# A change to a kernel

A Trainium2 kernel in raw Bass. Each change is traced through the code before it is run; then its result is given, and at the end why.

## The inputs

From the reference program:

~~~python
D_MODEL = 1024
BATCH = 1
SEQ = 256
DEPTH = 2
N_A_LAYERS = DEPTH // 2
N_B_LAYERS = DEPTH - N_A_LAYERS
EPS = 1e-6
PLE_DIM = 256
D_FF = ((8 * D_MODEL // 3 + 255) // 256) * 256
A_KEY_DIM = 128
A_HEADS = D_MODEL // A_KEY_DIM
A_VAL_DIM = D_MODEL // A_HEADS
A_WIDTH = A_HEADS * A_KEY_DIM
A_CHUNK = 64
B_HEADS = 16
B_NOPE = 128
B_ROPE = 64
B_VDIM = 128
B_Q_LORA = 512
B_KV_LORA = 256
Q_BLOCK = 128
ROPE_THETA = 10000.0
CHUNK = 64
NORM_EPS = 1e-6
SB_HEADS = 8
SB_HEAD_DIM = 64
SB_WIDTH = SB_HEADS * SB_HEAD_DIM
POOL_WINDOWS = (2, 4, 8, 16)
POOL_GROUPS = len(POOL_WINDOWS)
POOL_WIDTH = D_MODEL - SB_WIDTH
POOL_GROUP_DIM = POOL_WIDTH // POOL_GROUPS
EVEN_IN_WIDTH = 3 * SB_WIDTH + POOL_WIDTH
EVEN_MIX_WIDTH = SB_WIDTH + POOL_WIDTH
GLA_HEADS = 4
GLA_KEY_WIDTH = D_MODEL // 2
GLA_VALUE_WIDTH = D_MODEL
GLA_KEY_DIM = GLA_KEY_WIDTH // GLA_HEADS
GLA_VALUE_DIM = GLA_VALUE_WIDTH // GLA_HEADS
GLA_GATE_RANK = 16
GLA_TAU = 16.0
FFN_HIDDEN = 2816
CONV_WIDTH = 3
def setup_inputs(seed=0):
    out = dict(first_inputs(seed))
    for name, value in second_inputs(seed + 1).items():
        if name != "x":
            out[name + "_2"] = value
    return out
def setup_inputs(seed=0):
    import zlib
    import numpy as np
    out = dict(_drawn_inputs(seed))
    spreads = {}
    factors = {'a_out_gain': 3.8,
     'kv_norm_in': 8.0,
     'kv_latent_norm': 8.0,
     'b_q_norm': 8.0,
     'mix_norm_even_2': 3.008,
     'sb_q_gain_2': 8.0,
     'sb_k_gain_2': 8.0,
     'mix_norm_odd_2': 3.156,
     'gla_b_a_2': 8.0,
     'gla_o_gain_2': 6.632,
     'ffn_norm_2': 2.941,
     'ffn_conv_b_2': 5.959}
    for name, (base, spread) in spreads.items():
        noise = np.random.default_rng([zlib.crc32(name.encode()), seed]).standard_normal(out[name].shape)
        drawn = base * np.exp(spread * noise) if base else spread * noise
        out[name] = __import__('jax').numpy.asarray(drawn.astype(out[name].dtype))
    for name, factor in factors.items():
        out[name] = (out[name] * factor).astype(out[name].dtype)
    return out
~~~

## The kernel

This version passes the check below. Parts that the changes do not touch are left out, as marked.

~~~python
import numpy as np
from contextlib import ExitStack
import concourse.bass as bass
from concourse import mybir
F32 = mybir.dt.float32
F32R = mybir.dt.float32r
I32 = mybir.dt.int32
ALU = mybir.AluOpType
ACT = mybir.ActivationFunctionType
AX = mybir.AxisListType
P = 128
SEQ = 256
# ... lines 13 to 16 left out
NJ = FF // 256
# ... lines 18 to 39 left out
def segments(phases):
    segs = {}
    def add(name, n, per, T, tiles):
        segs[name] = Segment(name, n, per, T, tiles)
    def ffn(name, w_in, w_out):
        def up(j):
            return [(w_in, k, half * FF + (2 * j + n) * P) for half in range(2) for k in range(KD) for n in range(2)]
# ... lines 47 to 49 left out
        add(name + ".first", 1, *opening, lambda i: up(0))
        add(name + ".loop", NJ - 1, 3, 16, lambda i: up(i + 1) + down(i))
        add(name + ".last", 1, 1, 16, lambda i: down(NJ - 1))
    def mixer(name, n, proj, out, first, loop, last, opening=None):
        add(name + ".proj0", 1, *first, lambda i: (opening or proj)(0))
        add(name + ".proj1", 1, *first, lambda i: proj(1))
        add(name + ".loop", n - 2, *loop, lambda i: proj(i + 2) + out(i))
        add(name + ".out0", 1, *last, lambda i: out(n - 2))
        add(name + ".out1", 1, *last, lambda i: out(n - 1))
# ... lines 59 to 75 left out
    for ph in phases:
        kind, name = ph[0], ph[1]
        if kind in ("ffn", "conv"):
# ... lines 79 to 82 left out
        elif kind == "ple":
            add(name, 4, 3, 7, lambda i, w=ph[2]: [(f"ple_w_gate.{w}", k, (2 * i + n) * P) for k in range(KD) for n in range(2)]
                + [(f"ple_w_in.{w}", k, (2 * i + n) * P) for k in range(2) for n in range(2)])
        elif kind == "kv":
            add(name, 1, 3, 8, lambda i: [("kv_w_down", k, c) for k in range(KD) for c in (0, P, (256, 256))])
        elif kind == "dq":
            add(name, 1, 3, 11, lambda i: [("b_w_dq", k, n * P) for k in range(KD) for n in range(4)])
# ... lines 90 to 92 left out
        elif kind == "even":
            mixer(name, SB_PAIRS, even_proj,
                  lambda p: [("w_out_even_2", p + 4 * half, n * P) for half in range(2) for n in range(KD)],
                  (2, 16), (3, 16), (1, 16))
        elif kind == "odd":
            add(name + ".low", 1, 1, 8, lambda i: [("w_in_odd_2", k, ("pad16", 3072)) for k in range(KD)])
# ... lines 99 to 106 left out
PHASES = [
# ... lines 108 to 111 left out
    ("even", "even"), ("conv", "conv0", "ffn_w_up_2.0", "ffn_w_down_2.0"),
    ("odd", "odd"), ("conv", "conv1", "ffn_w_up_2.1", "ffn_w_down_2.1"),
]
NORM_OF = {"ffn0": ("norm_gains", 0), "hgrn": ("norm_gains", 8), "ffn1": ("norm_gains", 16), "ple0": ("norm_gains", 24),
# ... lines 116 to 118 left out
PARAMS = {}
for _name, _cols in (("norm_gains", 64), ("kv_norm_in", 8), ("kv_latent_norm", 2), ("b_q_norm", 4), ("final_norm", 8),
                     ("a_lb_logits", 16), ("a_out_gain", 1), ("mix_norm_even_2", 8), ("sb_q_gain_2", 1),
                     ("sb_k_gain_2", 1), ("pool_scale_2", 4), ("mix_norm_odd_2", 8), ("gla_b_a_2", 4),
                     ("gla_o_gain_2", 2), ("ffn_norm_2", 16), ("conv", 2 * 44 * 4)):
    PARAMS[_name] = (sum(c for _, c in PARAMS.values()), _cols)
N_PARAMS = sum(c for _, c in PARAMS.values())
CONSTS = {}
# ... lines 127 to 133 left out
def build(nc, weights, xT, pT, positions, params, pool_w, w_a2, consts, level_mask, out, phases=PHASES):
# ... lines 135 to 140 left out
    ffn_index = {ph[1]: n for n, ph in enumerate([q for q in phases if q[0] in ("ffn", "conv")])}
    ple_index = {ph[1]: n for n, ph in enumerate([q for q in phases if q[0] == "ple"])}
    conv_index = {ph[1]: n for n, ph in enumerate([q for q in phases if q[0] == "conv"])}
    acc_index = {ph[1]: n for n, ph in enumerate([q for q in phases if q[0] in ("ffn", "conv", "hgrn", "mla", "even", "odd")])}
    angles_in = phases[0][1] if phases[0][0] == "ffn" else None
    tables_from = 1 if angles_in else 0
    with ExitStack() as ctx:
        sems = {}
        def S(name):
            if name not in sems:
                sems[name] = ctx.enter_context(nc.semaphore(name))
            return sems[name]
        def sb(name, shape, dt=F32):
            return ctx.enter_context(nc.sbuf_tensor(name, shape, dt))
        def need(eng, name, value):
            if type(value) is int and value <= 0:
                return
            eng.wait_ge(S(name), value)
# ... lines 159 to 171 left out
        h_hi = sb("h_hi", [P, 2, SEQ], F32R)
        h_lo = sb("h_lo", [P, 2, SEQ], F32R)
        h_val = sb("h_val", [P, 2, SEQ])
# ... lines 175 to 177 left out
        work = sb("work", [P, 10880])
# ... lines 179 to 193 left out
        wk = ctx.enter_context(nc.psum_tensor("wk", [P, 4, 512], F32))
        def const(name, a=0, b=None):
            c0, n = CONSTS[name]
            return cst[:, c0 + a:c0 + (n if b is None else b)]
        def param(name, col=0, n=1):
            c0 = PARAMS[name][0]
            if type(col) is int:
                return par[:, c0 + col:c0 + col + n]
            return par[:, bass.ds(col + c0, n)]
# ... lines 203 to 212 left out
        def round_unit(act, seg, i, k):
            slot, turn = stream_at(seg, i, k)
            act.wait_ge(S(f"raw_landed{slot}"), turn * 16 + 16)
            need(act, "unit_used", seg.unit(i, k) - SLOTS + 1)
            nc.scalar.activation(w_hi[slot][:, 0:seg.T * P], raw[slot][:, 0:seg.T * P], ACT.Copy).then_inc(S("hi_ready"), 1)
# ... lines 218 to 256 left out
        def out_tiles(n_k):
            return [channel_tile(acc[:, n // 2, n % 2 * SEQ:n % 2 * SEQ + SEQ], h_hi[:, k, :], h_lo[:, k, :])
# ... lines 259 to 264 left out
        def pe_clear_acc(pe, name):
            pe.wait_ge(S("zero_ready"), 1)
            need(pe, "acc_read", 4 * acc_index[name])
            for b in range(4):
                nc.tensor.matmul(acc[:, b, :], zero[:, 0:P], zero[:, :], start=True, stop=False, skip_group_check=True)
        def dve_add_acc(v, name, factor, last_seg):
            def update(b):
# ... lines 272 to 275 left out
                ins = nc.vector.scalar_tensor_tensor(x[:, 2 * b:2 * b + 2, :], acc[:, b, :].rearrange("p (n t) -> p n t", n=2),
                                                     factor, x[:, 2 * b:2 * b + 2, :], ALU.mult, ALU.add)
                ins.then_inc(S("acc_read"), 1)
            return update
        def x_after(eng, n, pairs):
# ... lines 281 to 285 left out
            else:
                need(eng, "acc_read", 4 * acc_index[writers[-1][1]] + pairs)
        def x_ready(eng, name, pairs):
            x_after(eng, [ph[1] for ph in phases].index(name), pairs)
        def act_norm(act, name):
            nn = norm_index[name]
            gain, col = NORM_OF[name]
# ... lines 293 to 296 left out
            for k in range(KD):
                x_ready(act, name, k // 2 + 1)
                act_free_xhi(act, name)
                scale = both_gains[:, k:k + 1] if behind_final(name) else param(gain, col + k)
                nc.scalar.activation(x_hi[:, k, :], x[:, k, :], ACT.Copy, scale=scale).then_inc(S("xg_hi"), 1)
# ... lines 302 to 309 left out
            outputs = before[0] in ("ffn", "conv", "hgrn", "mla", "even", "odd")
            own = [s for s in segs.values() if s.name.split(".")[0] == before[1]]
            soon = phases[at][0] not in ("ffn", "conv")
# ... lines 313 to 324 left out
        fin_squares = work[:, 0:KD * SEQ].rearrange("p (k t) -> p k t", k=KD)
        fin_sum, fin_ln, fin_ln_2, fin_r1, fin_r1_sq, fin_ms, fin_r2 = (work[:, 8704 + ROWS * n:8704 + ROWS * n + ROWS] for n in range(7))
# ... lines 327 to 348 left out
        def dve_final(v):
            for k in range(KD):
                nc.vector.scalar_tensor_tensor(x[:, k, :], x[:, k, :], param("final_norm", k), fin_r1[:, 0:SEQ],
                                               ALU.mult, ALU.mult).then_inc(S("x_normed"), 1)
            v.wait_ge(S("x_normed"), KD)
        def act_free_xhi(act, name):
            u = x_free[name]
            need(act, "unit_used", u)
        def act_squares(act, name):
# ... lines 358 to 360 left out
            elif behind_final(name):
                need(act, "sumsq", nn - 1)
                for k in range(KD):
                    last = nc.scalar.activation(tmp[:, k, :], x[:, k, :], ACT.Square, scale=param("final_norm", k))
                last.then_inc(S("squares"), 1)
            else:
                need(act, "sumsq", nn)
# ... lines 368 to 383 left out
        def dve_norm(v, name, update=None):
            nn = norm_index[name]
            gain, col = NORM_OF[name]
# ... lines 387 to 389 left out
            for k in range(KD):
# ... lines 391 to 395 left out
                v.wait_ge(S("xg_hi"), xg_base[name] + k + 1)
                scale = both_gains[:, k:k + 1] if behind_final(name) else param(gain, col + k)
                nc.vector.scalar_tensor_tensor(x_lo[:, k, :], x[:, k, :], scale, x_hi[:, k, :].bitcast(F32),
                                               ALU.mult, ALU.subtract).then_inc(S("xg_lo"), 1)
            if behind_final(name):
                dve_sumsq(v, "final")
            dve_sumsq(v, name)
        def dve_sumsq(v, name):
            nn = norm_index[name]
            v.wait_ge(S("squares"), nn + 1)
            if name == "final":
                squares = fin_squares
            else:
                squares = tmp[:, :, :]
                need(v, "mean", nn - 1 if behind_final(name) else nn)
            nc.vector.tensor_reduce(norm_sum(name)[0], squares.rearrange("p k t -> p t k"), AX.X, ALU.add).then_inc(S("sumsq"), 1)
        def pe_mean(pe, name):
            if behind_final(name):
                pe_mean(pe, "final")
            nn = norm_index[name]
            total, bank = norm_sum(name)
            if nn == 0:
                pe.wait_ge(S("consts_landed"), 16)
            pe.wait_ge(S("sumsq"), nn + 1)
            nc.tensor.matmul(wk[:, bank, 0:SEQ], const("mean1024"), total, start=True, stop=True, skip_group_check=True)
            for b in range(TB):
                last = nc.tensor.matmul(wk[:, bank, SEQ + 2 * b:SEQ + 2 * b + 2], total[:, b * P:b * P + P], const("mean1024", 0, 2),
                                        start=False, stop=True, skip_group_check=True)
            last.then_inc(S("mean"), 1)
        def x_lo_ready(pe, name, k):
            pe.wait_ge(S("xg_lo"), xg_base[name] + k + 1)
        xg_base, x_free, n = {}, {}, 0
        proj_end = 0
        for ph in phases:
            name = ph[1]
            if name in norm_index:
                xg_base[name] = n
                x_free[name] = proj_end
                if ph[0] != "final":
                    n += KD
            if ph[0] != "final":
                own = [s for s in segs.values() if s.name.split(".")[0] == name]
                if ph[0] != "mla":
                    behind = {"ffn": 1, "conv": 1, "hgrn": 2, "even": 2, "odd": 2}.get(ph[0], 0)
                    proj_end = own[-1].base + own[-1].n * own[-1].per if not behind else own[-behind].base
        def ffn_segs(name):
            return segs[name + ".first"], segs[name + ".loop"], segs[name + ".last"]
        def pe_ffn(pe, name):
            first, loop, last = ffn_segs(name)
            n0 = ffn_index[name] * NJ
            def up(seg, i, j, opening=False):
                for half in range(2):
                    need(pe, "up_read", 2 * (n0 + j) - 1 + half)
                    hs = []
                    for k in range(KD):
                        for n in range(2):
                            hs.append(channel_tile(wk[:, half, n * SEQ:n * SEQ + SEQ], x_hi[:, k, :], x_lo[:, k, :],
                                                   start=(k == 0 and n == 0)))
                    if opening and half == 0:
                        for k in range(KD):
                            x_lo_ready(pe, name, k)
                            use_tiles(pe, seg, i, 2 * k, hs[2 * k:2 * k + 2])
                    elif opening:
                        use_tiles(pe, seg, i, 16, hs[:8])
                        pe_mean(pe, name)
                        use_tiles(pe, seg, i, 24, hs[8:])
                    else:
                        use_tiles(pe, seg, i, 16 * half, hs)
            up(first, 0, 0, opening=True)
            pe_clear_acc(pe, name)
            with pe.Fori(0, NJ - 1) as j:
                up(loop, j, j + 1)
                pe.wait_ge(S("h_lo_ready"), 2 * j + (2 * n0 + 1))
                use_tiles(pe, loop, j, 32, out_tiles(2)[:KD], "half_out_used", 39)
                pe.wait_ge(S("h_lo_ready"), 2 * j + (2 * n0 + 2))
                use_tiles(pe, loop, j, 40, out_tiles(2)[KD:])
            pe.wait_ge(S("h_lo_ready"), 2 * (n0 + NJ) - 1)
            use_tiles(pe, last, 0, 0, out_tiles(2)[:KD])
            pe.wait_ge(S("h_lo_ready"), 2 * (n0 + NJ))
            last_outputs(pe, last, 2)
# ... lines 476 to 482 stand in the diff
            c0 = conv_index[name] * NJ if conv else 0
            def group(j):
                if conv:
# ... lines 486 to 513 stand in the diff
            act_rstd(act, name)
            for k in range(first.per // 2, first.per):
                round_next(act, first, 0, k)
            group(0)
            hidden(0, first.base)
            if name == angles_in:
                act_angles(act)
            def body(j):
                round_next(act, loop, j, 0)
                round_next(act, loop, j, 1)
                group(j + 1)
                hidden(j + 1, loop.unit(j, 3), j + (ffn_index[name] * (NJ - 1) + 1))
                round_next(act, loop, j, 2)
            with act.Fori(0, NJ - 2) as j:
                body(j)
            body(NJ - 2)
        def dve_ffn(v, name, conv):
            first, loop, last = ffn_segs(name)
            n0 = ffn_index[name] * NJ
            c0 = conv_index[name] * NJ if conv else 0
            bank = [wk[:, b, :].rearrange("p (n t) -> p n t", n=2) for b in range(2)]
            def group(seg, i, j):
                unit_done(v, seg, i, 15 // seg.T)
                if conv:
                    need(v, "conv_last", 4 * (c0 + j) - 2)
                    need(v, "conv_two", 4 * (c0 + j) - 2)
                else:
                    need(v, "silu", n0 + j)
                o = 2 if conv else 0
                nc.vector.tensor_tensor(ff_gate[:, :, o:o + SEQ], bank[0], over_tokens(rstd[:, :], 2), ALU.mult).then_inc(S("up_read"), 1)
                unit_done(v, seg, i, 31 // seg.T)
                if conv:
                    need(v, "conv_last", 4 * (c0 + j))
                    need(v, "conv_two", 4 * (c0 + j))
                need(v, "h_ready", n0 + j)
                nc.vector.tensor_tensor(ff_up[:, :, o:o + SEQ], bank[1], over_tokens(rstd[:, :], 2), ALU.mult).then_inc(S("up_read"), 1)
                if conv:
                    for half in range(2):
                        src = (ff_gate, ff_up)[half]
                        for n in range(2):
# ... lines 554 to 581 stand in the diff
                nc.vector.memset(ff_up[:, :, 0:2], 0.0).then_inc(S("conv_pad"), 1)
                v.wait_ge(S("conv_pad"), 2 * conv_index[name] + 2)
            group(first, 0, 0)
            if name == angles_in:
                dve_angles(v)
            with v.Fori(0, NJ - 1) as j:
                group(loop, j, j + 1)
            return dve_add_acc(v, name, 0.5 if not conv else 1.0, last)
        class Steps:
            def __init__(self, sem, *names):
                self.sem, self.names = sem, names
            def done(self, ins, name):
                assert name in self.names
                ins.then_inc(S(self.sem), 1)
            def after(self, eng, i, name):
                need(eng, self.sem, i * len(self.names) + (self.names.index(name) + 1))
        def scan(out_, decay, add, first=0.0):
            return nc.vector.tensor_tensor_scan(out_, decay, add, first, ALU.mult, ALU.add)
        def mul(out_, a, b):
            return nc.vector.tensor_tensor(out_, a, b, ALU.mult)
        def take(*shape_of):
            at, out_ = 0, []
            for n in shape_of:
                out_.append(work[:, at:at + n])
                at += n
            assert at <= work.shape[1], at
            return out_
        def tiles(ap, n):
            return ap.rearrange("p (n t) -> p n t", n=n)
        def mixer_segs(name):
            return [segs[f"{name}.{s}"] for s in ("proj0", "proj1", "loop", "out0", "out1")]
        def out_used(name, i):
            _, _, loop, out0, _ = mixer_segs(name)
            if type(i) is int:
                if i == 0:
                    return 0
                if i == loop.n + 1:
                    return out0.unit(0, 1)
            return loop.unit(i - 1, loop.per)
        def proj_place(name, i):
            proj0, proj1, loop, _, _ = mixer_segs(name)
            if type(i) is int and i < 2:
                return (proj0, proj1)[i], 0
            return loop, i - 2
        def opening_tiles(pe, name, seg, handlers, each):
            for k in range(KD):
                x_lo_ready(pe, name, k)
                use_tiles(pe, seg[0], seg[1], each * k, handlers[each * k:each * k + each])
        def side_by_side(*hs):
            return [h for group in zip(*hs) for h in group]
        def x_tiles(dst, start, tokens=False):
            if tokens:
                return [token_tile(dst, x_hi[:, k, :], x_lo[:, k, :], start and k == 0) for k in range(KD)]
            return [channel_tile(dst, x_hi[:, k, :], x_lo[:, k, :], start and k == 0) for k in range(KD)]
        hg_f, hg_r, hg_q, hg_k, hg_lf, hg_b, hg_ex, hg_qt, hg_kt, hg_st, hg_v, hg_g, hg_sg, hg_sq, hg_ln, hg_rms, hg_n = take(
            256, 512, 256, 256, 256, 256, 2048, 2048, 2048, 384, 256, 256, 256, 256, 256, 256, 256)
        hg_diff = tmp[:, :, :].rearrange("p k t -> p (k t)")
        HG_ROUNDS = ((LEVELS, 0, 1, 2), (3, 4, 5, 6))
        HG_P_SCORES = Steps("hgrn_scores", "round_a", "across", "round_b")
        HG_P_O = Steps("hgrn_o", "o")
        HG_P_MEAN = Steps("hgrn_o_mean", "mean")
        HG_A_GATES = Steps("hgrn_sigmoids", "f", "minus_f", "log_f", "decays")
        HG_A_OUT_GATE = Steps("hgrn_gate_sigmoid", "sigmoid")
        HG_A_SQUARE = Steps("hgrn_square", "square")
        HG_A_OUT = Steps("hgrn_act_out", "ln", "rms", "hi")
        HG_V_PREP = Steps("hgrn_prepared", "f", "q", "k", "b", "diff", "scaled")
        HG_V_VALUES = Steps("hgrn_values", "v", "gate")
        HG_V_GATHER = Steps("hgrn_gathered", "a0", "a1", "a2", "a3", "across", "b0", "b1", "b2", "b3")
        HG_V_OUT = Steps("hgrn_out", "normed", "y", "lo")
        HG_V_0 = Steps("hgrn_setup", "max", "m0", "m1", "sum", "recip", "lb", "one_minus", "zeroed")
        HG_A_0 = Steps("hgrn_act_setup", "e0", "e1")
        lb, one_lb = small[:, 0:8], small[:, 8:16]
        def halves(ap, m):
            view = ap.rearrange("p (n h m) -> p n h m", h=2, m=m)
            return view[:, :, 0, :], view[:, :, 1, :]
        def pe_hgrn(pe):
            proj0, _, loop, out0, out1 = mixer_segs("hgrn")
            kt, qt = tiles(hg_kt, 8), tiles(hg_qt, 8)
            def round_(i, rnd):
                for slot, level in enumerate(HG_ROUNDS[rnd]):
# ... lines 662 to 728 left out
        def act_hgrn(act):
# ... lines 730 to 753 left out
            def hi(i):
                HG_V_OUT.after(act, i, "y")
                need(act, "unit_used", out_used("hgrn", i))
                HG_A_OUT.done(nc.scalar.activation(h_hi[:, 0, :], h_val[:, 0, :], ACT.Copy), "hi")
# ... lines 758 to 798 left out
        def dve_hgrn(v):
# ... lines 800 to 811 left out
            def prepare(i):
# ... lines 813 to 818 left out
                for level in range(LEVELS):
# ... lines 820 to 823 left out
                    nc.vector.tensor_tensor(diff_q[:, c].rearrange("p (n m) -> p n m", m=m), upper, last, ALU.subtract)
                    nc.vector.tensor_tensor(diff_k[:, c].rearrange("p (n m) -> p n m", m=m), last, lower, ALU.subtract)
                nc.vector.tensor_copy(diff_q[:, 896:1024], hg_b[:, P:SEQ])
                HG_V_PREP.done(nc.vector.tensor_tensor(diff_k[:, 896:1024], hg_b[:, P - 1:P].to_broadcast([P, P]), hg_b[:, 0:P],
                                                       ALU.subtract), "diff")
# ... lines 829 to 859 left out
            def y(i):
                HG_V_OUT.after(v, i, "normed")
                HG_A_OUT_GATE.after(v, i, "sigmoid")
                HG_V_OUT.done(nc.vector.scalar_tensor_tensor(h_val[:, 0, :], hg_n, param("a_out_gain"), hg_sg, ALU.mult, ALU.mult), "y")
            def lo(i):
                HG_A_OUT.after(v, i, "hi")
                HG_V_OUT.done(nc.vector.tensor_tensor(h_lo[:, 0, :], h_val[:, 0, :], h_hi[:, 0, :].bitcast(F32), ALU.subtract), "lo")
# ... lines 867 to 889 left out
            HG_V_0.done(nc.vector.tensor_tensor(small[:, 48:56], small[:, 16:24], small[:, 24:32], ALU.add), "sum")
# ... lines 891 to 895 left out
            HG_V_0.done(nc.vector.tensor_scalar(one_lb, lb, -1.0, 1.0, ALU.mult, ALU.add), "one_minus")
# ... lines 897 to 916 left out
        def dve_hgrn_bounds(v):
            l0, l1 = param("a_lb_logits", 0, 8), param("a_lb_logits", 8, 8)
# ... lines 919 to 921 left out
            HG_V_0.done(nc.vector.tensor_tensor(small[:, 32:40], l0, top, ALU.subtract), "m0")
            HG_V_0.done(nc.vector.tensor_tensor(small[:, 40:48], l1, top, ALU.subtract), "m1")
# ... lines 924 to 926 left out
        def pe_ple(pe, name):
            seg, p0 = segs[name], ple_index[name]
            for i in range(4):
# ... lines 930 to 937 left out
                for k in range(2):
                    for n in range(2):
                        hs.append(channel_tile(wk[:, in_bank, n * SEQ:n * SEQ + SEQ], h_hi[:, k, :], h_lo[:, k, :], k == 0 and n == 0))
# ... lines 941 to 949 left out
        def act_ple(act, name):
# ... lines 951 to 953 left out
            nc.scalar.activation(h_hi[:, :, :], p_in[:, p0, :, :], ACT.Copy).then_inc(S("ple_p_hi"), 1)
# ... lines 955 to 965 left out
        def dve_ple(v, name):
            seg, p0 = segs[name], ple_index[name]
            v.wait_ge(S("ple_p_hi"), p0 + 1)
            nc.vector.tensor_tensor(h_lo[:, :, :], p_in[:, p0, :, :], h_hi[:, :, :].bitcast(F32), ALU.subtract).then_inc(S("ple_p_lo"), 1)
            v.wait_ge(S("rstd_ready"), 2 * norm_index[name] + 2)
            for i in range(4):
# ... lines 972 to 978 left out
                PL_V.done(nc.vector.tensor_tensor(x[:, 2 * i:2 * i + 2, :], x[:, 2 * i:2 * i + 2, :], tiles(pl_mix, 2), ALU.add), "added")
# ... lines 980 to 1005 left out
        def act_latent(act, name):
# ... lines 1007 to 1019 left out
            for half in range(2):
                LA_V.after(act, li, f"normed{half}")
                k0, k1 = half * nk // 2, (half + 1) * nk // 2
                LA_A.done(nc.scalar.activation(hi[:, k0:k1, :], tiles(la_n[:, k0 * SEQ:k1 * SEQ], nk // 2), ACT.Copy), f"hi{half}")
        def dve_latent(v, name):
# ... lines 1025 to 1029 left out
            if name == "kv":
# ... lines 1031 to 1037 left out
                nc.vector.tensor_tensor(k_rope[:, :], kr_a, kr_b, ALU.add).then_inc(S("kr_turned"), 1)
# ... lines 1039 to 1041 left out
            for half in range(2):
                for k in range(half * nk // 2, (half + 1) * nk // 2):
                    last = nc.vector.scalar_tensor_tensor(la_n[:, k * SEQ:k * SEQ + SEQ], lat[:, k, :], param(gain, k), la_rms, ALU.mult, ALU.mult)
                LA_V.done(last, f"normed{half}")
            for half in range(2):
                LA_A.after(v, li, f"hi{half}")
                k0, k1 = half * nk // 2, (half + 1) * nk // 2
                LA_V.done(nc.vector.tensor_tensor(lo[:, k0:k1, :], tiles(la_n[:, k0 * SEQ:k1 * SEQ], nk // 2),
                                                  hi[:, k0:k1, :].bitcast(F32), ALU.subtract), f"lo{half}")
        def dve_angles(v):
# ... lines 1052 to 1061 left out
            for which, dst in ((0.0, sin), (0.25, cos)):
                link(nc.vector.tensor_scalar(turns, ang, 1.0 / TWO_PI, which, ALU.mult, ALU.add))
                link(nc.vector.tensor_scalar(turns, turns, ROUND, None, ALU.add))
                link(nc.vector.tensor_scalar(whole, turns, ROUND, None, ALU.subtract))
                link(nc.vector.scalar_tensor_tensor(red, whole, -TWO_PI_1, ang, ALU.mult, ALU.add))
                link(nc.vector.scalar_tensor_tensor(red, whole, -TWO_PI_2, red, ALU.mult, ALU.add))
                link(nc.vector.scalar_tensor_tensor(red, whole, -TWO_PI_3, red, ALU.mult, ALU.add))
                link(nc.vector.tensor_scalar(red, red, which * TWO_PI, PI_MAX, ALU.add, ALU.min))
# ... lines 1070 to 1173 left out
        def act_mla(act):
# ... lines 1175 to 1184 left out
            def hi(i):
                ML_V_OUT.after(act, i, "o")
                need(act, "unit_used", out_used("mla", i))
                ML_A_OUT.done(nc.scalar.activation(h_hi[:, :, :], h_val[:, :, :], ACT.Copy), "hi")
# ... lines 1189 to 1205 left out
        def dve_mla(v):
# ... lines 1207 to 1219 left out
            def rotate(i):
# ... lines 1221 to 1225 left out
                ML_V_ROT.done(nc.vector.tensor_tensor(ml_qr, ml_qa, ml_qb, ALU.add), "qr")
            def scores(i):
# ... lines 1228 to 1230 left out
                ML_V_SOFT.done(nc.vector.tensor_tensor(sc, wk[:, 2:4, 0:384], mask, ALU.add), "masked")
# ... lines 1232 to 1245 left out
            def out(i):
                ML_P_O.after(v, i, "o")
                ML_V_OUT.done(nc.vector.tensor_copy(h_val[:, :, :], tiles(wk[:, 0, :], 2)), "o")
            def lo(i):
                ML_V_OUT.after(v, i, "o")
                ML_A_OUT.after(v, i, "hi")
                ML_V_OUT.done(nc.vector.tensor_tensor(h_lo[:, :, :], h_val[:, :, :], h_hi[:, :, :].bitcast(F32), ALU.subtract), "lo")
# ... lines 1253 to 1374 left out
        def act_even(act):
# ... lines 1376 to 1398 left out
            def hi(i):
                EV_V_OUT.after(act, i, "pool")
                need(act, "unit_used", out_used("even", i))
                EV_A_OUT.done(nc.scalar.activation(h_hi[:, :, :], h_val[:, :, :], ACT.Copy), "hi")
# ... lines 1403 to 1423 left out
        def dve_even(v):
            dve_rstd(v, "even")
            nc.vector.tensor_scalar(sb_gain, param("sb_q_gain_2"), 0.125, None, ALU.mult).then_inc(S("even_gain"), 1)
# ... lines 1427 to 1430 left out
            def normed(i):
# ... lines 1432 to 1434 left out
                EV_V_NORMED.done(nc.vector.scalar_tensor_tensor(ev_k, ev_qk[:, SEQ:512], param("sb_k_gain_2"), ev_rms[:, SEQ:512],
# ... lines 1436 to 1444 left out
            def stick(i):
                EV_A_SOFTPLUS.after(v, i, "ln")
                for h in range(2):
                    last = nc.vector.scalar_tensor_tensor(ev_sp[:, h * 384:h * 384 + 384], wk[:, 2 + h, 0:384], 0.0,
                                                          ev_a[:, h * 384:h * 384 + 384], ALU.max, ALU.add)
                EV_V_STICK.done(last, "sp")
                EV_V_STICK.after(v, i, "sp")
                EV_V_STICK.done(nc.vector.tensor_tensor(per_head(ev_arg), wk[:, 2:4, 0:384], per_head(ev_sp), ALU.subtract), "arg")
                EV_V_STICK.done(nc.vector.tensor_tensor(per_head(ev_m), per_head(ev_sp), ev_visible, ALU.mult), "m")
            def weights_arg(i):
                EV_P_LATER.after(v, i, "later")
                EV_V_STICK.after(v, i, "arg")
                EV_V_LATER.done(nc.vector.tensor_tensor(per_head(ev_arg), per_head(ev_arg), wk[:, 2:4, 0:384], ALU.subtract), "arg")
# ... lines 1458 to 1460 left out
            def out(i):
# ... lines 1462 to 1464 left out
                EV_V_OUT.done(nc.vector.tensor_copy(h_val[:, 0, :], wk[:, 2, 0:SEQ]), "o")
                EV_P_O.after(v, i, "pooled")
                EV_V_OUT.done(nc.vector.tensor_copy(ev_pool, wk[:, 0, 0:SEQ]), "pooled")
            def pool(i):
                EV_P_O.after(v, i, "pool")
                EV_V_OUT.done(nc.vector.tensor_scalar(h_val[:, 1, :], wk[:, 0, SEQ:512], param("pool_scale_2", i), None, ALU.mult), "pool")
            def lo(i):
                EV_A_OUT.after(v, i, "hi")
                EV_V_OUT.done(nc.vector.tensor_tensor(h_lo[:, :, :], h_val[:, :, :], h_hi[:, :, :].bitcast(F32), ALU.subtract), "lo")
# ... lines 1474 to 1503 left out
        OD_A_SILU = Steps("odd_silu", "silu")
# ... lines 1505 to 1588 left out
        def act_odd(act):
# ... lines 1590 to 1605 left out
            def silu(i):
                OD_V_R.after(act, i, "r")
                OD_V_OUT.after(act, i - 1, "y")
                OD_A_SILU.done(nc.scalar.activation(od_sr, od_r, ACT.Silu), "silu")
# ... lines 1610 to 1620 left out
            def hi(i):
                OD_V_OUT.after(act, i, "y")
                need(act, "unit_used", out_used("odd", i))
                OD_A_OUT.done(nc.scalar.activation(h_hi[:, :, :], h_val[:, :, :], ACT.Copy), "hi")
# ... lines 1625 to 1631 left out
            silu(0)
            round_next(act, proj0, 0, 2)
            for i in range(GLA_HEADS):
# ... lines 1635 to 1645 left out
                if has_next:
# ... lines 1647 to 1651 left out
                    silu(i + 1)
# ... lines 1653 to 1657 left out
        def dve_odd(v):
# ... lines 1659 to 1669 left out
            def r(i):
                seg, at = proj_place("odd", i)
                unit_done(v, seg, at, 31 // seg.T)
                OD_A_SILU.after(v, i - 1, "silu")
                OD_V_R.done(nc.vector.tensor_tensor(tiles(od_r, 2), tiles(wk[:, 1, :], 2), over_tokens(rstd[:, :], 2), ALU.mult), "r")
            def z(i):
                OD_P_LOGIT.after(v, i, "logit")
                OD_A_OUT.after(v, i - 1, "ln")
                OD_V_KEYS.done(nc.vector.tensor_scalar(od_z, wk[:, 0, SEQ:512], param("gla_b_a_2", i), None, ALU.add), "z")
            def running_sum(i):
                OD_A_DECAY.after(v, i, "ln")
                OD_V_KEYS.after(v, i, "z")
                OD_V_KEYS.done(nc.vector.scalar_tensor_tensor(od_g, od_z, 0.0, od_a, ALU.min, ALU.subtract), "g")
# ... lines 1683 to 1711 left out
            def y(i):
                OD_V_OUT.after(v, i, "normed")
                OD_A_SILU.after(v, i, "silu")
                OD_A_OUT.after(v, i - 1, "hi")
                OD_V_OUT.after(v, i - 1, "lo")
                for n in range(2):
                    last = nc.vector.scalar_tensor_tensor(h_val[:, n, :], od_n[:, n * SEQ:n * SEQ + SEQ], param("gla_o_gain_2", n),
                                                          od_sr[:, n * SEQ:n * SEQ + SEQ], ALU.mult, ALU.mult)
                OD_V_OUT.done(last, "y")
            def lo(i):
                OD_A_OUT.after(v, i, "hi")
                OD_V_OUT.done(nc.vector.tensor_tensor(h_lo[:, :, :], h_val[:, :, :], h_hi[:, :, :].bitcast(F32), ALU.subtract), "lo")
# ... lines 1724 to 1750 left out
        def _(sp):
            tables_behind = segs[angles_in + ".loop"] if angles_in else next(iter(segs.values()))
            for s in segs.values():
                w = weights[s.name]
                def load(i, k, row, free_at):
                    need(sp, "lo_ready", free_at)
# ... lines 1757 to 1785 left out
        def _(g):
            nc.gpsimd.memset(zero[:, :].bitcast(F32), 0.0).then_inc(S("zero_ready"), 1)
            nc.gpsimd.memset(eps[:, :], EPS).then_inc(S("eps_ready"), 1)
            for s in segs.values():
                def rest(i, k):
                    slot = stream_at(s, i, k)[0]
                    g.wait_ge(S("hi_ready"), s.unit(i, k) + 1)
                    nc.gpsimd.tensor_tensor(w_lo[slot][:, 0:s.T * P], raw[slot][:, 0:s.T * P],
                                            w_hi[slot][:, 0:s.T * P].bitcast(F32), ALU.subtract).then_inc(S("lo_ready"), 1)
# ... lines 1795 to 1802 left out
        def _(act):
# ... lines 1804 to 1806 left out
            for ph in phases:
                kind, name = ph[0], ph[1]
                if kind in ("ffn", "conv"):
                    act_ffn(act, name, kind == "conv")
# ... lines 1811 to 1819 left out
        def _(pe):
            for n, ph in enumerate(phases):
# ... lines 1822 to 1824 left out
                if kind in ("ffn", "conv"):
# ... lines 1826 to 1835 left out
        def _(v):
# ... lines 1837 to 1839 left out
            for n, ph in enumerate(phases):
# ... lines 1841 to 1845 left out
                if n + 1 < len(phases) and phases[n + 1][0] == "final":
                    nc.vector.tensor_tensor(both_gains, param("final_norm", 0, KD), param("mix_norm_even_2", 0, KD),
# ... lines 1848 to 1854 left out
                if kind in ("ffn", "conv"):
                    update = dve_ffn(v, name, kind == "conv")
# ... lines 1857 to 1898 left out
    before = (j < s) * 1.0
# ... lines 1900 to 1916 left out
def _sources(a):
    src = {"a_w_in": a["a_w_in"][0], "a_w_out": a["a_w_out"][0], "kv_w_down": a["kv_w_down"], "kv_w_up": a["kv_w_up"],
# ... lines 1919 to 1921 left out
    for layer in range(2):
        for half in range(2):
            src[f"ffn_w_in.{2 * layer + half}"] = a["ffn_w_in"][layer, half]
            src[f"ffn_w_out.{2 * layer + half}"] = a["ffn_w_out"][layer, half]
        src[f"ple_w_gate.{layer}"], src[f"ple_w_in.{layer}"] = a["ple_w_gate"][layer], a["ple_w_in"][layer]
        src[f"ffn_w_up_2.{layer}"], src[f"ffn_w_down_2.{layer}"] = a["ffn_w_up_2"][layer], a["ffn_w_down_2"][layer]
    return src
def _inputs(a, phases=PHASES):
    src = _sources(a)
    arrays = {}
    for s in segments(phases)[0].values():
        w = np.zeros((s.n * s.per, P, s.T, P), np.float32)
        for i in range(s.n):
            for t, (name, row, cols) in enumerate(s.tiles(i)):
                w[i * s.per + t // s.T, :, t % s.T] = _tile(src[name], row, cols)
        arrays["w_" + s.name.replace(".", "_")] = w.reshape(s.n * s.per, P, s.T * P)
    conv = np.concatenate([a["ffn_conv_w_2"], a["ffn_conv_b_2"][:, None, :]], axis=1)
    conv = conv.reshape(2, 4, 44, P).transpose(3, 0, 2, 1).reshape(P, 2 * 44 * 4)
    by_name = {"a_out_gain": _columns(a["a_out_gain"]), "sb_q_gain_2": _columns(np.concatenate([a["sb_q_gain_2"].ravel()] * 2)),
               "sb_k_gain_2": _columns(np.concatenate([a["sb_k_gain_2"].ravel()] * 2)), "conv": conv}
# ... lines 1942 to 1958 left out
~~~

## The check

Each version is built for the chip and then run in the instruction-level simulator with its race detector on. The run must end, and the outputs must be finite and agree with the reference within bounds. A version can fail by a data race, a semaphore race, a deadlock, NaN or inf, wrong values, a read of memory that it has not written, or a refusal by the build. The simulator fills memory that was never written with NaN and refuses most reads of bytes that still belong to an earlier tile.

## Change 1, to the kernel above

~~~diff
--- before.py
+++ after.py
@@ -476,7 +476,7 @@
         ff_gate = work[:, 0:2 * 258].rearrange("p (n t) -> p n t", n=2)
         ff_up = work[:, 516:1032].rearrange("p (n t) -> p n t", n=2)
         ff_act = work[:, 1032:1032 + 512].rearrange("p (n t) -> p n t", n=2)
-        cv = [work[:, 1544 + 512 * q:2056 + 512 * q].rearrange("p (n t) -> p n t", n=2) for q in range(6)]
+        cv = [wk[:, 2 + half, :].rearrange("p (n t) -> p n t", n=2) for half in range(2)]
         def act_ffn(act, name, conv):
             first, loop, last = ffn_segs(name)
             n0 = ffn_index[name] * NJ
@@ -486,28 +486,28 @@
                     for half in range(2):
                         act.wait_ge(S("up_read"), 2 * (n0 + j) + 1 + half)
                         src = (ff_gate, ff_up)[half]
-                        need(act, "conv_one", 4 * (c0 + j) - 4 + 2 * half + 2)
+                        need(act, "h_lo_ready" if half == 0 else "h_ready", (2 if half == 0 else 1) * (n0 + j))
                         for n in range(2):
                             tile = j * 2 + (22 * half + n)
                             col = (tile + 44 * conv_index[name]) * 4
                             nc.scalar.activation(cv[half][:, n, :], src[:, n, 2:258], ACT.Identity, scale=param("conv", col + 2),
                                                  bias=param("conv", col + 3)).then_inc(S("conv_last"), 1)
                     act.wait_ge(S("conv_two"), 4 * (c0 + j) + 2)
-                    need(act, "h_ready", n0 + j)
-                    nc.scalar.activation(ff_act, cv[4], ACT.Silu).then_inc(S("silu"), 1)
+                    nc.scalar.activation(ff_act, cv[0], ACT.Silu).then_inc(S("silu"), 1)
                 else:
                     act.wait_ge(S("up_read"), 2 * (n0 + j) + 1)
                     need(act, "h_ready", n0 + j)
                     nc.scalar.activation(ff_act, ff_gate[:, :, 0:SEQ], ACT.Silu).then_inc(S("silu"), 1)
+            h_src = cv[0] if conv else h_val
             def hidden(j, used, half_used=0):
                 act.wait_ge(S("h_ready"), n0 + j + 1)
                 if type(j) is int and j == 0:
                     need(act, "unit_used", used)
                 else:
                     act.wait_ge(S("half_out_used"), half_used)
-                nc.scalar.activation(h_hi[:, 0, :], h_val[:, 0, :], ACT.Copy).then_inc(S("h_hi_ready"), 1)
+                nc.scalar.activation(h_hi[:, 0, :], h_src[:, 0, :], ACT.Copy).then_inc(S("h_hi_ready"), 1)
                 need(act, "unit_used", used)
-                nc.scalar.activation(h_hi[:, 1, :], h_val[:, 1, :], ACT.Copy).then_inc(S("h_hi_ready"), 1)
+                nc.scalar.activation(h_hi[:, 1, :], h_src[:, 1, :], ACT.Copy).then_inc(S("h_hi_ready"), 1)
             act_norm(act, name)
             for k in range(first.per // 2):
                 round_next(act, first, 0, k)
@@ -554,28 +554,24 @@
                             col = (j * 2 + (22 * half + n) + 44 * conv_index[name]) * 4
                             v.wait_ge(S("conv_last"), 4 * (c0 + j) + 2 * half + n + 1)
                             v.wait_ge(S("up_read"), 2 * (n0 + j) + 1 + half)
-                            need(v, "conv_two", 4 * (c0 + j) - 4 + 2 * half + n + 1)
-                            nc.vector.scalar_tensor_tensor(cv[2 + half][:, n, :], src[:, n, 1:257], param("conv", col + 1),
+                            nc.vector.scalar_tensor_tensor(cv[half][:, n, :], src[:, n, 1:257], param("conv", col + 1),
                                                            cv[half][:, n, :], ALU.mult, ALU.add).then_inc(S("conv_one"), 1)
-                        if half == 0:
-                            need(v, "silu", n0 + j)
-                        else:
-                            need(v, "h_ready", n0 + j)
                         for n in range(2):
                             col = (j * 2 + (22 * half + n) + 44 * conv_index[name]) * 4
                             v.wait_ge(S("conv_one"), 4 * (c0 + j) + 2 * half + n + 1)
-                            nc.vector.scalar_tensor_tensor(cv[4 + half][:, n, :], src[:, n, 0:256], param("conv", col),
-                                                           cv[2 + half][:, n, :], ALU.mult, ALU.add).then_inc(S("conv_two"), 1)
+                            nc.vector.scalar_tensor_tensor(cv[half][:, n, :], src[:, n, 0:256], param("conv", col),
+                                                           cv[half][:, n, :], ALU.mult, ALU.add).then_inc(S("conv_two"), 1)
                     v.wait_ge(S("conv_two"), 4 * (c0 + j) + 4)
                 else:
                     v.wait_ge(S("up_read"), 2 * (n0 + j) + 2)
                 v.wait_ge(S("silu"), n0 + j + 1)
                 need(v, "h_hi_ready", 2 * (n0 + j))
                 need(v, "h_lo_ready", 2 * (n0 + j))
-                nc.vector.tensor_tensor(h_val[:, :, :], ff_act, cv[5] if conv else ff_up[:, :, 0:SEQ], ALU.mult).then_inc(S("h_ready"), 1)
+                h_dst = cv[0] if conv else h_val
+                nc.vector.tensor_tensor(h_dst[:, :, :], ff_act, cv[1] if conv else ff_up[:, :, 0:SEQ], ALU.mult).then_inc(S("h_ready"), 1)
                 for k in range(2):
                     v.wait_ge(S("h_hi_ready"), 2 * (n0 + j) + (k + 1))
-                    nc.vector.tensor_tensor(h_lo[:, k, :], h_val[:, k, :], h_hi[:, k, :].bitcast(F32), ALU.subtract).then_inc(S("h_lo_ready"), 1)
+                    nc.vector.tensor_tensor(h_lo[:, k, :], h_dst[:, k, :], h_hi[:, k, :].bitcast(F32), ALU.subtract).then_inc(S("h_lo_ready"), 1)
             v.wait_ge(S("rstd_ready"), 2 * norm_index[name] + 2)
             if conv:
                 nc.vector.memset(ff_gate[:, :, 0:2], 0.0).then_inc(S("conv_pad"), 1)
~~~

### Trace

1. Hunks, in order.
 - `cv` changes from six SBUF slices of `work` to two PSUM views, `wk[:, 2, :]` and `wk[:, 3, :]`, each [P, 2, 256] fp32.
 - `act_ffn.group` replaces the `conv_one` need with `h_lo_ready >= 2*(n0+j)` for half 0 and `h_ready >= n0+j` for half 1. Silu reads `cv[0]` and loses its `h_ready` need.
 - `hidden` reads `h_src`, which is `cv[0]` (bank 2) in conv phases.
 - The DVE group runs both taps in place on `cv[half]` and drops the `conv_two`, `silu` and `h_ready` needs.
 - The product goes to `cv[0]` in bank 2, and `h_lo` subtracts from there.

2. Shapes and operand legality. `wk` is [P, 4, 512] fp32, so one bank is 512 values and splits into 2 x 256. ScalarE and VectorE may write 4-byte values to PSUM. A VectorE instruction may take only one PSUM tensor input. The taps read `src` (SBUF) and `cv[half]` (PSUM). The product reads `ff_act` (SBUF) and `cv[1]` (PSUM). `h_lo` reads `h_dst` (PSUM) and `h_hi` (SBUF). Each has one PSUM input, so legality closes.

3. First trip, j=0 of conv0, with n0 and c0 as bases. ACT waits `up_read >= 2*n0+1` and writes `cv[0]` n=0, then n=1, taking `conv_last` to 4*c0+2. After `up_read >= 2*n0+2` it writes `cv[1]`, reaching 4*c0+4. DVE tap one waits `conv_last >= 4*c0+2*half+n+1`. Tap two waits `conv_one` at the same offset. In-place reads therefore find their own column half written, and no byte is read before it exists.

4. Does Silu see a finished `cv[0]`, and is it protected from the product? ACT waits `conv_two >= 4*(c0+j)+2`. DVE writes `h_dst` only after `silu >= n0+j+1` and `conv_two >= 4*(c0+j)+4`. Both directions are ordered.

5. May Silu overwrite `ff_act` while the previous product reads it? Its own need is gone, but half 1 of the same ACT group has already waited `h_ready >= n0+j`, which the previous product increments. That wait covers it.

6. Reuse at a middle trip, j=5. ACT writes `cv[0]` after `h_lo_ready >= 2*(n0+5)`, so both `h_lo` subtracts of j=4 are complete. Each of those waited on `h_hi_ready`, so both ACT copies of j=4 are complete too. `cv[1]` was last read by the product of j=4, and `h_ready >= n0+5` covers that. The byte ranges are safe across trips. The last trip, j=NJ-1, uses the same formulas.

7. Can the new `h_lo_ready` wait deadlock? `body(j)` calls `group(j+1)`, which needs `2*(n0+j+1)`. Those increments come from DVE group j, which needs the `h_hi_ready` of `hidden(j)`, and ACT issued that earlier. `hidden(j)` waits on PE progress that depends on the outputs of j-1, not on `group(j+1)`. No cycle appears.

8. Other users of banks 2 and 3. PE `up` writes banks 0 and 1. `pe_mean` writes the bank that `norm_sum` names, whose definition is left out. In any case `cv` is first written only after `up_read`, which follows `rstd_ready`, which follows ACT's read of the mean. The next `pe_mean` waits on `sumsq` after the DVE update. The even phase's readers of bank 2 precede the residual that feeds conv0's norm. No overlap is found with the mean or the neighbouring phases.

9. Order inside one bank. The old `cv` lay in SBUF, where column halves n=0 and n=1 were independent. In PSUM both halves of `cv[0]` share bank 2 on all 128 partitions. The Trainium skill's PSUM page says two engines on one bank and quadrant at once collide even at disjoint columns, reads against reads included, and that the guard must be by bank.
 - DVE's first tap for half=0, n=0 waits only for `conv_last >= 4*(c0+j)+1`. ACT's next instruction writes `cv[0][:, 1, :]` and raises it to +2. Is there another wait ordering them? DVE's `up_read` wait concerns its own writes. ACT's wait before that loop is `h_lo_ready` of the previous trip. Neither orders ACT's n=1 write against DVE's n=0 read and write of bank 2.
 - The same holds in bank 3: DVE half=1, n=0 waits for +3 while ACT's write giving +4 is free to run.

10. Does timing hide this? For half 0, ACT can start at `up_read` +1 while DVE waits for the PE units of the second half, so ACT probably finishes early. For half 1, DVE first runs four operations on bank 2, about 0.3 us each, while ACT needs two of about 0.4 us. Those pairs may not overlap in a given run, though no semaphore says so.

11. The hidden pair is tighter. ACT copies `h_src[:, 0, :]` and increments `h_hi_ready`. DVE waits `h_hi_ready >= 2*(n0+j)+1` and at once reads `h_dst[:, 0, :]` from bank 2. ACT meanwhile passes `need(act, "unit_used", used)` and reads `h_src[:, 1, :]` from bank 2. At j=0 that wait repeats one already met, so ACT goes straight on and both engines read bank 2 together. Before the change, both read `h_val` in SBUF, where ACT and DVE have separate ports and nothing collides.

12. Do the removed waits matter beyond this? The `conv_two`, `silu` and `h_ready` needs guarded `cv[2]` to `cv[5]`, which no longer exist. The surviving waits of steps 4 to 6 cover the bytes. `ff_gate` and `ff_up` keep their `conv_last` and `conv_two` needs.

13. Weighing. Values, counts, legality and progress all close. What remains is same-bank access by ACT and DVE with nothing between them: the `conv_last` n=1 write against the `conv_one` n=0 access in banks 2 and 3, met first at j=0 of conv0, then the `h_hi` n=1 read against the `h_lo` n=0 read in bank 2. The byte ranges are disjoint, so a detector that works only on bytes or on actual overlap in time could let the first pair through, which leaves real doubt. With bank conflicts counted as races, the forecast is a PSUM bank conflict between ScalarE and VectorE in the conv phase.

Verdict before the run: it fails with a data race (chance of passing: 39 in 100).

### Result

The version failed with a data race.

~~~text
PsumBankConflict: PSUM bank conflict (core 0): DVE READ(wk) and the earlier Activation WRITE(wk) both use PSUM bank 6, partitions 0-31, and nothing orders them: the earlier instruction is Activation instruction #685 and engine DVE is only synchronized with Activation instructions through #684.
Prior Instruction I-2327 : ACT Activation out=[dt.float32@wk_set+1280:[[2048, 128], [1, 256]]] in=[dt.float32@work_set+260:[[10880, 128], [1, 256]], dt.float32@par_set+154:[[499, 128], [1, 1]], dt.float32@par_set+153:[[499, 128], [1, 1]], 0] func=ActivationFunctionType.Identity  update:S[conv_last]++1
Current Instruction I-10113 : DVE TensorScalarPtr wait:S[up_read]>=89 out=[dt.float32@wk_set+1024:[[2048, 128], [1, 256]]] in=[dt.float32@work_set+1:[[10880, 128], [1, 256]], dt.float32@par_set+148:[[499, 128], [1, 1]], dt.float32@wk_set+1024:[[2048, 128], [1, 256]]] op0=AluOpType.mult reverse0=False op1=AluOpType.add reverse1=False apply_transpose=False is_tensor_scalar_addr=False is_scalar_tensor_tensor=True is_tensor_tensor_scan=False negate_second_output=False  update:S[conv_one]++1
~~~

## Trying a fix

Steps 9 and 11 already found this fault. The message is step 9's pair at `conv0`'s first trip: I-2327 writes `cv[0][:, 1, :]` (wk+1280), I-10113 reads `cv[0][:, 0, :]` (wk+1024), and DVE is synchronized through #684, not #685. Both `conv_last` and `h_hi_ready` need whole-bank counts.

~~~diff
--- before.py
+++ after.py
@@ -553,5 +553,5 @@
                         for n in range(2):
                             col = (j * 2 + (22 * half + n) + 44 * conv_index[name]) * 4
-                            v.wait_ge(S("conv_last"), 4 * (c0 + j) + 2 * half + n + 1)
+                            v.wait_ge(S("conv_last"), 4 * (c0 + j) + 2 * half + 2)
                             v.wait_ge(S("up_read"), 2 * (n0 + j) + 1 + half)
                             nc.vector.scalar_tensor_tensor(cv[half][:, n, :], src[:, n, 1:257], param("conv", col + 1),
@@ -571,5 +571,5 @@
                 nc.vector.tensor_tensor(h_dst[:, :, :], ff_act, cv[1] if conv else ff_up[:, :, 0:SEQ], ALU.mult).then_inc(S("h_ready"), 1)
                 for k in range(2):
-                    v.wait_ge(S("h_hi_ready"), 2 * (n0 + j) + (k + 1))
+                    v.wait_ge(S("h_hi_ready"), 2 * (n0 + j) + (2 if conv else k + 1))
                     nc.vector.tensor_tensor(h_lo[:, k, :], h_dst[:, k, :], h_hi[:, k, :].bitcast(F32), ALU.subtract).then_inc(S("h_lo_ready"), 1)
             v.wait_ge(S("rstd_ready"), 2 * norm_index[name] + 2)
~~~

Each first tap now follows both ACT writes of its bank, and each conv `h_lo` read follows both ACT copies. Silu, the product and the next trip's writes are already ordered by `conv_two`, `silu`, `h_ready` and `h_lo_ready`. The second copy waits only for earlier PE outputs, so the later `h_lo` should close no cycle. The remaining risk is an unprinted user of banks 2 and 3 at a phase boundary, which seems small. Chance of passing: 87 in 100.

The patched version passed the check.

The pass confirms both waits together and that no deadlock follows. The `h_hi_ready` hunk was not tested alone, and the patched version was not run on a chip. The patch cures the fault with real order and keeps the whole change. It gives up the overlap of the n=0 tap with the n=1 write, and of the n=0 `h_lo` with the n=1 copy. The forecast's words on the second copy rest partly on the left-out `unit`.

## Why change 1 failed

The deciding rule, from the Trainium skill's PSUM page, is to guard by bank and quadrant, even for disjoint columns. Before the change `cv` and `h_val` lay in SBUF, where these ScalarE and VectorE accesses to disjoint columns need no order.

On a chip, an overlap in time raises `PSUM_COLLISION` and mostly corrupts the read or drops the write. Whether the reported pair overlaps depends on timing; the `h_hi` pair likely does (not run).

The trace in hindsight. Step 9 decided it. Step 11's second pair is real by the same page rule. The patched version orders it with the `h_hi_ready` hunk; the failing run stopped earlier, so no run reported that pair.

Step 10 is false in "ACT needs two of about 0.4 us": with two `[128,1]` pointer operands the Trainium skill's ScalarE page gives 186 + 2·93 + 0.833·256 ≈ 585 ns each. The VectorE estimate there is a guess as well. The ordering finding does not rest on either.

Step 8 rested partly on left-out lines. The result settles step 13's doubt: disjoint bytes do not excuse an unordered pair, because the checker orders by bank.

To carry over. When a buffer shared by two engines moves from SBUF to PSUM, recheck every per-slice wait (here n and k). Where the slices share a bank and a quadrant, each pair of accesses from different engines must be ordered, read-against-read pairs included. Slices in different banks or different quadrants need no such order.
